# A change to a kernel

A Trainium2 kernel in Tile. Each change is traced through the code before it is run; then its result is given, and at the end why.

## The inputs

From the reference program:

~~~python
D_MODEL = 1024
BATCH = 1
SEQ = 512
DEPTH = 1
SSD_EXPAND = 2
D_INNER = SSD_EXPAND * D_MODEL
SSD_HEAD_DIM = 64
SSD_HEADS = D_INNER // SSD_HEAD_DIM
SSD_GROUPS = 4
SSD_HEADS_PER_GROUP = SSD_HEADS // SSD_GROUPS
D_STATE = 128
D_CONV = 5
SSD_CHUNK = 128
CONV_DIM = D_INNER + 2 * SSD_GROUPS * D_STATE
NORM_EPS = 1e-5
ATTN_HEAD_DIM = 64
DIL_PATTERNS = ((128, 1), (512, 4), (2048, 16))
N_PATTERNS = len(DIL_PATTERNS)
HEADS_PER_PATTERN = 4
ATTN_HEADS = N_PATTERNS * HEADS_PER_PATTERN
ATTN_WIDTH = ATTN_HEADS * ATTN_HEAD_DIM
ATTN_OUT_WIDTH = HEADS_PER_PATTERN * ATTN_HEAD_DIM
D_FF = 4 * D_MODEL
N_BRANCHES = 2
IN_SPLITS = (D_INNER, CONV_DIM, SSD_HEADS, SSD_HEADS, ATTN_WIDTH, ATTN_WIDTH, ATTN_WIDTH, N_BRANCHES * D_MODEL)
IN_COLS = sum(IN_SPLITS)
kernel_name = "hybrid_ssd_dilated_attn_gated_deepnorm"
_drawn_inputs = setup_inputs
def setup_inputs(seed: int = 0) -> dict:
    key = jax.random.key(seed)
    ks = jax.random.split(key, 24)
    beta = (8.0 * DEPTH) ** -0.25
    nrm = lambda k, shape: jax.random.normal(k, shape, dtype=jnp.float32)
    def dt_bias(k):
        dt = jnp.exp(jax.random.uniform(k, (SSD_HEADS,), minval=math.log(1e-3), maxval=math.log(1e-1)))
        return dt + jnp.log(-jnp.expm1(-dt))
    return {
        "x": nrm(ks[0], (BATCH, SEQ, D_MODEL)),
        "w_in": nrm(ks[1], (D_MODEL, IN_COLS)) * D_MODEL ** -0.5,
        "b_gate": 0.02 * nrm(ks[2], (N_BRANCHES * D_MODEL,)),
        "conv_w": nrm(ks[3], (D_CONV, CONV_DIM)) * D_CONV ** -0.5,
        "conv_b": 0.02 * nrm(ks[4], (CONV_DIM,)),
        "dt_bias_f": dt_bias(ks[5]),
        "dt_bias_b": dt_bias(ks[6]),
        "a_log_f": jnp.log(jax.random.uniform(ks[7], (SSD_HEADS,), minval=1.0, maxval=16.0)),
        "a_log_b": jnp.log(jax.random.uniform(ks[8], (SSD_HEADS,), minval=1.0, maxval=16.0)),
        "d_skip": 1.0 + 0.1 * nrm(ks[9], (SSD_HEADS,)),
        "ssd_norm_w": 1.0 + 0.1 * nrm(ks[10], (D_INNER,)),
        "w_proj_ssd": nrm(ks[11], (D_INNER, D_MODEL)) * D_INNER ** -0.5 * beta,
        "w_proj_attn": nrm(ks[12], (ATTN_OUT_WIDTH, D_MODEL)) * ATTN_OUT_WIDTH ** -0.5 * beta,
        "w_out": nrm(ks[13], (D_MODEL, D_MODEL)) * D_MODEL ** -0.5 * beta,
        "ln1_g": 1.0 + 0.1 * nrm(ks[14], (D_MODEL,)),
        "ln1_b": 0.02 * nrm(ks[15], (D_MODEL,)),
        "w_up": nrm(ks[16], (D_MODEL, D_FF)) * D_MODEL ** -0.5 * beta,
        "w_down": nrm(ks[17], (D_FF, D_MODEL)) * D_FF ** -0.5 * beta,
        "ln2_g": 1.0 + 0.1 * nrm(ks[18], (D_MODEL,)),
        "ln2_b": 0.02 * nrm(ks[19], (D_MODEL,)),
    }
def setup_inputs(seed=0):
    import zlib
    import numpy as np
    out = dict(_drawn_inputs(seed))
    spreads = {}
    factors = {'b_gate': 8.0,
     'conv_b': 8.0,
     'd_skip': 6.31,
     'ssd_norm_w': 3.61,
     'ln1_b': 2.86,
     'ln2_b': 2.859}
    for name, (base, spread) in spreads.items():
        noise = np.random.default_rng([zlib.crc32(name.encode()), seed]).standard_normal(out[name].shape)
        drawn = base * np.exp(spread * noise) if base else spread * noise
        out[name] = __import__('jax').numpy.asarray(drawn.astype(out[name].dtype))
    for name, factor in factors.items():
        out[name] = (out[name] * factor).astype(out[name].dtype)
    return out
~~~

## The kernel

This version passes the check below. Parts that the changes do not touch are left out, as marked.

~~~python
import math
from contextlib import ExitStack
import numpy as np
import concourse.bass as bass
import concourse.tile as tile
from concourse import mybir
from concourse._compat import with_exitstack
F32 = mybir.dt.float32
F32R = mybir.dt.float32r
AF = mybir.ActivationFunctionType
ALU = mybir.AluOpType
AX = mybir.AxisListType
P = 128
S = 512
D = 1024
KT = D // P
NCH = S // P
HEADS = 32
GROUPS = 4
HD = 64
EPS = 1e-5
ALPHA = 2.0 ** 0.25
NEG = -1e30
NU = 2
UP_ORDER = [range(8), [4, 5, 6, 7, 0, 1, 2, 3]]
DN_ORDER = [6, 7, 4, 5]
QT = 1.36
CS = 3
WARM = 9
PRIO = 100
TAIL = 4
QT = 1.36
QUOTA = [4, 4, 5, 15]
V_CW, V_CB, V_BG, V_DSK, V_NW = 0, 120, 144, 160, 176
def f32(ap):
    return ap.bitcast(F32)
@with_exitstack
def hybrid_layer_kernel(ctx: ExitStack, tc: tile.TileContext, t: dict, out: bass.AP):
    nc = tc.nc
    act, dve, pool, pe, dma = nc.scalar, nc.vector, nc.gpsimd, nc.tensor, nc.sync
    const = ctx.enter_context(tc.tile_pool(name="const", bufs=1))
    wp = ctx.enter_context(tc.tile_pool(name="wp", bufs=2))
    dram = ctx.enter_context(tc.tile_pool(name="dram", bufs=1, space=bass.MemoryType.DRAM))
    ident = const.tile([P, P], F32, name="ident")
    epsv = const.tile([P, 32], F32, name="epsv")
    pool.memset(epsv[:, 0:1], 4.0 * EPS)
    pool.memset(epsv[:, 1:2], EPS)
    dr_acr = dram.tile([64, S], F32, name="dr_acr")
    dr_ear = dram.tile([64, S], F32, name="dr_ear")
    dr_qk = dram.tile([12, P, S], F32, name="dr_qk")
    dr_v = dram.tile([S, 768], F32, name="dr_v")
    dr_gate = dram.tile([16, P, S], F32, name="dr_gate")
    dr_st = dram.tile([S, 8], F32, name="dr_st")
    dr_w0 = dram.tile([S, 4], F32, name="dr_w0")
    fillers = [("q", j) for j in range(6)] + [("k", j) for j in range(6)] + [("g", j) for j in range(16)]
    def col_tile(kind, j):
        base = {"z": 0, "x": 16, "B": 32, "C": 36, "q": 40, "k": 46, "g": 52}[kind]
        return t["w_in"][base + j]
    class Stream:
        def __init__(self):
            self.srcs, self.raw, self.hl, self.n, self.end = [], {}, {}, 0, None
        def add(self, ap, width=1024, hold=None):
            self.srcs.append((ap, width, hold))
        def load(self, i):
            if i < len(self.srcs) and i not in self.raw and (self.end is None or i < self.end):
                ap, width, hold = self.srcs[i]
                r = wp.tile([P, 1024], F32, name=f"wraw{i}", tag="wraw", bufs=3)
                if i:
                    dma.dma_start(r[:, :width], ap)
                else:
                    act.dma_start(r[:, :512], ap[:, :512])
                    dma.dma_start(r[:, 512:width], ap[:, 512:])
                self.raw[i] = r
        def prep(self, i):
            if i < len(self.srcs) and i not in self.hl and (self.end is None or i < self.end):
# ... lines 76 to 80 left out
                if hold:
                    h = held[hold[0]].tile([P, 1024], F32R, name=f"wh{i}", tag=f"h{hold[1]}", bufs=1)
                    l = held[hold[0]].tile([P, 1024], F32R, name=f"wl{i}", tag=f"l{hold[1]}", bufs=1)
                else:
                    h = wp.tile([P, 1024], F32R, name=f"wh{i}", tag="wh", bufs=2)
                    l = wp.tile([P, 1024], F32R, name=f"wl{i}", tag="wl", bufs=2)
                with tc.high_priority(PRIO):
# ... lines 88 to 90 left out
                    else:
# ... lines 92 to 94 left out
                        dve.tensor_sub(l[:, 512:width], r[:, 512:width], f32(h[:, 512:width]))
                self.hl[i] = (h, l)
        def get(self, ahead=1):
            i = self.n
            self.n += 1
            self.prep(i)
            for j in range(i, i + 4):
                self.load(j)
            for j in range(i + 1, i + 1 + ahead):
                self.prep(j)
            return self.hl.pop(i)
    held = {}
    ws = Stream()
    def quarters(ps, wh, wl, rs, late="w", first=True, last=True):
        sl = lambda w, k: w[:, k * P:(k + 1) * P]
        hh = [(sl(wh, k), rh) for k, (rh, rl) in enumerate(rs)]
        hl = [(sl(wh, k), rl) for k, (rh, rl) in enumerate(rs)]
        lh = [(sl(wl, k), rh) for k, (rh, rl) in enumerate(rs)]
        a, b = (hl, lh) if late == "w" else (lh, hl)
        seq = [p for pair in zip(hh, a) for p in pair] + b
        for n, (l, r) in enumerate(seq):
# ... lines 116 to 120 left out
    def mm3(ps, ls, rs, first=True, last=True, check=True):
        n = len(ls)
        for i, ((lh, ll), (rh, rl)) in enumerate(zip(ls, rs)):
            pe.matmul(ps, lh, rh, start=(first and i == 0), stop=False, skip_group_check=not check)
            pe.matmul(ps, lh, rl, start=False, stop=False, skip_group_check=not check)
            ins = pe.matmul(ps, ll, rh, start=False, stop=(last and i == n - 1), skip_group_check=not check)
        return ins
    edge = ctx.enter_context(tc.tile_pool(name="edge", bufs=1, side="right"))
    edge.tile([P, 56], F32, name="edge")
    yp_ctx = ExitStack()
    yp = yp_ctx.enter_context(tc.tile_pool(name="yp", bufs=1, side="right"))
    ys = [yp.tile([P, S], F32, name=f"y{j}", tag="y", bufs=17) for j in range(16)]
    ps_ctx = ExitStack()
    psp = ps_ctx.enter_context(tc.tile_pool(name="psp", bufs=2, space=bass.MemoryType.PSUM))
    def ps_tile(tag, name, bufs):
        return psp.tile([P, 512], F32, name=name, tag=tag, bufs=bufs)
    pa = ExitStack()
    cp = pa.enter_context(tc.tile_pool(name="cp", bufs=1))
    tri = cp.tile([P, 5, P], F32, name="tri")
    vec = cp.tile([P, 192], F32, name="vec")
    dtv = cp.tile([P, P], F32, name="dtv")
    t_le, t_ge, t_gt, t_lt, ones = (tri[:, i, :] for i in range(5))
    xp = pa.enter_context(tc.tile_pool(name="xp", bufs=1))
    sp = pa.enter_context(tc.tile_pool(name="sp", bufs=2))
# ... lines 145 to 167 left out
    xh = [xp.tile([P, S], F32R, name=f"xh{k}") for k in range(KT)]
    xl = [xp.tile([P, S], F32R, name=f"xl{k}") for k in range(KT)]
    xs_hl = list(zip(xh, xl))
    warm = sp.tile([P, S], mybir.dt.bfloat16, name="warm", tag="sq", bufs=2)
# ... lines 172 to 176 left out
    for k in range(KT):
        xr.append(sp.tile([P, S], F32, name=f"xr{k}", tag="x", bufs=8))
# ... lines 179 to 189 left out
    def split_x(k):
        if k < KT:
            with tc.high_priority(PRIO):
                for cs in ((slice(0, S),) if k else (slice(0, 256), slice(256, S))):
                    act.copy(xh[k][:, cs], xr[k][:, cs])
                dve.tensor_sub(xl[k], xr[k], f32(xh[k]))
    dve.tensor_scalar(vec[:, V_CW:V_DSK], vec[:, V_CW:V_DSK], 0.5, None, op0=ALU.mult)
    tok = cp.tile([P, NCH, P], F32, name="tok")
    acr = cp.tile([P, NCH, 64], F32, name="acr")
    wdec = cp.tile([P, NCH, 64], F32, name="wdec")
    etot = cp.tile([P, NCH, 64], F32, name="etot")
    def v_dt_stage():
# ... lines 202 to 207 left out
        for k in range(KT):
            wh, wl = ws.get()
            split_x(k + 2)
            for i in range(NCH):
# ... lines 212 to 220 left out
        na = sp.tile([P, 64], F32, name="na", tag="acc", bufs=2)
        act.activation(na, dtv[:, 64:128], AF.Exp)
        dve.tensor_scalar(na, na, -1.0, None, op0=ALU.mult)
        tl = lambda n: sp.tile([P, NCH, 64], F32, name="dt" + n, tag=n, bufs={"G1": 4, "U": 2, "sq": 2}.get(n, 1))
        xb, e, w1, d1 = tl("G1"), tl("G2"), tl("U"), tl("sq")
        for i in range(NCH):
            dve.tensor_add(xb[:, i, :], pd[i][:, 256:320], dtv[:, 0:64])
            vs = sp.tile([P, 2, S], F32, name=f"vs{i}", tag="be", bufs=2).rearrange("p a s -> p (a s)")
# ... lines 229 to 241 left out
    def cumsum_stage():
# ... lines 243 to 260 left out
        rows = sp.tile([64, S], F32, name="rows", tag="xw", bufs=1)
        act.copy(rows, pr[:64, :])
        dma.dma_start(dr_acr, rows)
        erows = sp.tile([64, S], F32, name="erows", tag="xwh", bufs=2)
# ... lines 265 to 267 left out
    def conv_silu(ps, ci, dst):
        w = lambda k: vec[:, V_CW + ci * 5 + k:V_CW + ci * 5 + k + 1]
        acc = sp.tile([P, S], F32, name=f"acc{ci}", tag="acc", bufs=2)
        act.activation(acc, ps, AF.Identity, bias=vec[:, V_CB + ci:V_CB + ci + 1], scale=w(2))
        for k, (o0, o1, i0, i1) in ((0, (2, S, 0, S - 2)), (1, (1, S, 0, S - 1)), (3, (0, S - 1, 1, S)), (4, (0, S - 2, 2, S))):
            dve.scalar_tensor_tensor(acc[:, o0:o1], ps[:, i0:i1], w(k), acc[:, o0:o1], op0=ALU.mult, op1=ALU.add)
        act.activation(dst, acc, AF.Tanh)
        dve.scalar_tensor_tensor(dst, dst, 1.0, acc, op0=ALU.add, op1=ALU.mult)
    def tile_task(kind, j):
        wh, wl = ws.get()
        ps = ps_tile("mm", f"ps_{kind}{j}", 3)
        yield from quarters(ps, wh, wl, xs_hl)
        evict(kind, j, ps)
        yield QT
    def evict(kind, j, ps):
        if kind == "x":
            dst = sp.tile([P, S], F32, name=f"x{j}", tag="x", bufs=8)
            conv_silu(ps, j, dst)
            fm["x", j] = dst
        elif kind in "BC":
            dst = sp.tile([P, S], F32, name=f"{kind}{j}", tag=kind, bufs=2)
# ... lines 289 to 294 left out
        elif kind == "g":
            st = xp.tile([P, S], F32, name=f"g{j}", tag="stage", bufs=2)
            act.activation(st, ps, AF.Tanh, scale=0.5, bias=vec[:, V_BG + j:V_BG + j + 1])
            dma.dma_start(dr_gate[j], st)
        else:
            st = xp.tile([P, S], F32, name=f"{kind}{j}", tag="stage", bufs=2)
# ... lines 301 to 307 left out
    def bg(seq):
        for k, j in seq:
            yield from tile_task(k, j)
    ch = lambda c: slice(c * P, (c + 1) * P)
    h3 = lambda ap: ap.rearrange("p (h d) -> p h d", h=8)
    tail = {}
    def norm(g):
        ps = ps_tile("tp", f"ps_ms{g}", 3)
        pe.matmul(ps, ones, tail[g], start=True, stop=True)
        rr = sp.tile([P, S], F32, name=f"rr{g}", tag="sq", bufs=2)
        act.activation(rr, ps, AF.Ln, bias=epsv[:, 0:1], scale=1.0 / 512.0)
        act.activation(rr, rr, AF.Exp, scale=-0.5)
        for j in range(4 * g, 4 * g + 4):
            dve.scalar_tensor_tensor(ys[j], ys[j], vec[:, V_NW + j:V_NW + j + 1], rr, op0=ALU.mult, op1=ALU.mult)
    def y_out(ys_):
        pys = []
        for n, (g, pr, xt, ms, sqs) in enumerate(ys_):
            py = ps_tile(*(("y", f"ps_y{4 * g + pr}", 2) if n < 2 else ("tp", f"ps_y{4 * g + pr}", 3)))
            for c in range(NCH):
                for hh in range(2):
                    hs = slice((pr * 2 + hh) * HD, (pr * 2 + hh + 1) * HD)
                    pe.matmul(py[hh * HD:(hh + 1) * HD, ch(c)], xt[c][:, hs], ms[hh][:, ch(c)], start=True, stop=True)
            pys.append(py)
        for (g, pr, xt, ms, sqs), py in zip(ys_, pys):
            j = 4 * g + pr
            dve.tensor_add(fm["x", j], fm["x", j], py)
    def gate(ys_):
        for g, pr, xt, ms, sqs in ys_:
            j = 4 * g + pr
            dve.tensor_mul(ys[j], ys[j], fm["x", j])
            sq = sp.tile([P, S], F32, name=f"sq{j}", tag="sq", bufs=2)
            act.activation(sq, ys[j], AF.Square)
            if pr:
                pool.tensor_add(sq, sq, sqs[-1])
            sqs.append(sq)
            tail[g] = sq
    late = [None]
    rows_of, be_of = {}, {}
    def load_rows(h):
        if h < HEADS:
            for d in range(2):
                rows_of[h, d] = sp.tile([P, S], F32, name=f"bc{h}_{d}", tag="bc", bufs=4)
                dma.dma_start(rows_of[h, d], dr_acr[d * 32 + h:d * 32 + h + 1, :].to_broadcast([P, S]))
    def load_be(j):
        if j < 16:
            be_of[j] = sp.tile([P, 2, S], F32, name=f"be{j}", tag="be", bufs=2)
            for hh in range(2):
                dma.dma_start(be_of[j][hh * HD:(hh + 1) * HD], dr_ear.rearrange("(d h) s -> h d s", d=2)[2 * j + hh:2 * j + hh + 1].to_broadcast([HD, 2, S]))
    def ssd(g):
        xs = [fm["x", 4 * g + j] for j in range(4)]
        B, C = fm["B", g], fm["C", g]
# ... lines 359 to 361 left out
        bth = sp.tile([P, S], F32R, name=f"bth{g}", tag="bth", bufs=1)
        btl = sp.tile([P, S], F32R, name=f"btl{g}", tag="btl", bufs=1)
# ... lines 364 to 369 left out
        for i, m in enumerate((t_le, t_ge)):
            cbm = sp.tile([P, NCH, P], F32, name=f"cb{i}_{g}", tag=f"cb{i}", bufs=1)
# ... lines 372 to 378 left out
        for c in range(NCH):
# ... lines 380 to 382 left out
            xtok = sp.tile([P, S], F32, name=f"xt{g}_{c}", tag="xt", bufs=4)
# ... lines 384 to 390 left out
        def weigh(i, d, c):
            hs = slice(d * 32 + g * 8, d * 32 + g * 8 + 8)
            xw = sp.tile([P, S], F32, name=f"xw{g}_{d}_{c}", tag="xw", bufs=1)
            dve.tensor_mul(h3(xw), h3(xt[c]), bc(wdec[:, c, hs]))
            xwh = sp.tile([P, S], F32R, name=f"xwh{g}_{d}_{c}", tag="xwh", bufs=2)
            xwl = sp.tile([P, S], F32R, name=f"xwl{g}_{d}_{c}", tag="xwl", bufs=2)
            ins = act.copy(xwh, xw)
            dve.tensor_sub(xwl, xw, f32(xwh))
            xws.append((xwh, xwl))
            return ins
        weigh(*steps[0])
        ready = late[0]
        for n, (i, d, c) in enumerate(steps):
# ... lines 404 to 410 left out
            pv = sp.tile([P, S], F32, name=f"pv{g}_{d}_{nx}", tag="pv", bufs=6)
# ... lines 412 to 422 left out
        def head(pr, hh):
            h = g * 8 + pr * 2 + hh
            bf, bb = rows_of.pop((h, 0)), rows_of.pop((h, 1))
            U = sp.tile([P, S], F32, name=f"U{h}", tag="U", bufs=2)
            tag, bufs = (("G1", 4), ("G1", 4), ("xwh", 2), ("xwl", 2))[pr]
            G1 = sp.tile([P, S], F32, name=f"G1_{h}", tag=tag, bufs=bufs)
# ... lines 429 to 439 left out
            else:
                G2 = sp.tile([P, S], F32, name=f"G2_{h}", tag="G2", bufs=1)
# ... lines 442 to 524 left out
    mx = mp.enter_context(tc.tile_pool(name="mx", bufs=1, reuse_waits="tile"))
    mixa = [mx.tile([P, S], F32, name=f"mixa{d}", tag="mix", bufs=9) for d in range(8)]
    mixl = []
    ath = [mx.tile([P, S], F32R, name=f"ath{i}") for i in range(2)]
    atl = [mx.tile([P, S], F32R, name=f"atl{i}") for i in range(2)]
    yhp = yp_ctx.enter_context(tc.tile_pool(name="yhp", bufs=1, side="right", reuse_waits="tile"))
    gp = yp_ctx.enter_context(tc.tile_pool(name="gp", bufs=2, side="right", reuse_waits="tile"))
    yh = [yhp.tile([P, S], F32R, name=f"yh{j}") for j in range(16)]
    yl = []
    for j in range(16):
        yl.append(yp.tile([P, S], F32R, name=f"yl{j}", tag="y", bufs=17))
# ... lines 536 to 539 left out
    ap = at_ctx.enter_context(tc.tile_pool(name="ap", bufs=1, reuse_waits="tile"))
    aq = at_ctx.enter_context(tc.tile_pool(name="aq", bufs=1, side="right", reuse_waits="tile"))
    def attention():
        vc = ap.tile([P, 4, 512], F32, name="vc")
        acs = [ap.tile([P, S], F32, name=f"ac{i}", tag="vf", bufs=2) for i in range(2)]
        v0 = ap.tile([P, 5, 256], F32, name="v0")
        qk, pt0 = {}, {}
        def tile_qk(n):
            qk[n] = [(ap if n % 2 else aq).tile([P, S], F32, name=f"{x}{n}", tag=f"{x}{n % 2}", bufs=1) for x in "qk"]
        def load_qk(n):
            dma.dma_start(qk[n][0], dr_qk[n])
            dma.dma_start(qk[n][1], dr_qk[6 + n])
        def tile_pt0(n):
            pt0[n // 4, n % 4] = ap.tile([P, 256], F32, name=f"pt0_{n // 4}{n % 4}")
# ... lines 554 to 558 left out
        b12 = ap.tile([P, 8, P], F32, name="b12")
        ptc = {(gg, jj): ap.tile([P, 4, P], F32, name=f"pt{gg}_{jj}") for gg in range(2) for jj in range(4)}
        tts = [ap.tile([P, 4, P], F32, name=f"tt{n}", tag="tt", bufs=3) for n in range(3)]
        st0 = ap.tile([P, NCH, 2, 4], F32, name="st0")
        stc = ap.tile([P, 2, 2, 4, 4], F32, name="stc")
        nm0 = ap.tile([P, NCH, 4], F32, name="nm0")
        nmc = ap.tile([P, 2, 4, 4], F32, name="nmc")
        s0 = ap.tile([P, 4, 2, 4], F32, name="s0")
        mxx = ap.tile([P, 4, 4], F32, name="mxx")
        wg = ap.tile([P, 3, 4, 4], F32, name="wg")
        td = ap.tile([P, 3, 4, 4], F32, name="td")
        w0 = ap.tile([P, NCH, 4], F32, name="w0")
        b0 = aq.tile([P, 4, 256], F32, name="b0")
# ... lines 572 to 574 left out
        load_qk(1)
        dma.dma_start(b12, t["bias12"])
        kr = [(max(0, P * b - 64), min(S, P * b + 192)) for b in range(NCH)]
        yield 4.0
        def pair_tiles(n, name):
            tag, bufs = (("tp", 3), ("y", 2))[n]
            return [ps_tile(tag, f"{name}_{hh}", bufs) for hh in range(2)]
# ... lines 582 to 610 left out
        for gg in range(2):
            for i in range(2):
# ... lines 613 to 622 left out
                for hh in range(2):
                    jj = i * 2 + hh
                    pt = ptc[gg, jj]
                    dve.tensor_add(pt, pss[hh].rearrange("p (r k) -> p r k", r=4), b12[:, gg * 4 + jj:gg * 4 + jj + 1, :].to_broadcast([P, 4, P]))
                    ms = stc[:, gg, 0, :, jj]
                    dve.reduce_max(ms, pt, axis=AX.X)
# ... lines 629 to 653 left out
        def tt_tile(name):
            nt[0] += 1
            n = nt[0] % 7
            if n < 4:
                return (aq, ap)[n // 2].tile([P, 4, P], F32, name=name, tag=("q0", "k0", "q1", "k1")[n], bufs=1)
            return ap.tile([P, 4, P], F32, name=name, tag="tt", bufs=3)
        def class_t(i, hh, gg):
            jj = 2 * i + hh
            pt = ptc[gg, jj]
            dve.tensor_mul(pt, pt, wg[:, 1 + gg, :, jj].unsqueeze(2).to_broadcast([P, 4, P]))
            ps = ps_tile("tp", f"ps_pt{gg}_{jj}", 3)
            for r in range(4):
                pe.transpose(ps[:, r * P:(r + 1) * P], pt[:, r, :], ident)
            tt = tt_tile(f"tt{gg}_{jj}")
            act.copy(tt.rearrange("p r q -> p (r q)"), ps)
            return tt
        def class_v(i, ptt):
            pcl[i] = ps_tile("y", f"ps_ac{i}", 2)
            for r in range(4):
                for gg in range(2):
                    for hh in range(2):
                        v = vc[:, r, (gg * 2 + i) * P + hh * HD:(gg * 2 + i) * P + (hh + 1) * HD]
                        pe.matmul(pcl[i][hh * HD:(hh + 1) * HD, r * P:(r + 1) * P], v, ptt[hh, gg][:, r, :], start=(gg == 0), stop=(gg == 1))
# ... lines 677 to 693 left out
        def near_v(i, b, tt):
            if b == 0:
                pn[i] = ps_tile("y", f"ps_an{i}", 2)
            for q, (c0, c1, ck) in enumerate(cuts[b]):
                for hh in range(2):
                    pr = slice(hh * HD, (hh + 1) * HD)
                    n = c1 - c0
                    pe.matmul(pn[i][pr, b * P:(b + 1) * P], v0[:n, ck, (2 * i + hh) * HD:(2 * i + hh + 1) * HD], tt[:n, q * 2 + hh, :], start=(q == 0), stop=(q == 1))
            if b == NCH - 1:
                merge(i)
        def merge(i):
            ac = acs[i]
            act.copy(ac.rearrange("p (i r) -> p i r", r=4), pcl[i].rearrange("p (r i) -> p i r", r=4))
            dve.tensor_add(ac, ac, pn[i])
            act.copy(ath[i], ac)
            dve.tensor_sub(atl[i], ac, f32(ath[i]))
        todo = []
        def later():
            while todo:
                todo.pop(0)()
# ... lines 714 to 729 left out
    def proj_a(d, i):
        wh, wl = ws.get()
        if i == 0:
            ps_a[d] = ps_tile("mm", f"ps_pa{d}", 3)
        ps = ps_a[d]
        yield from quarters(ps, wh, wl, y_hl[i * 8:i * 8 + 8], "y" if d == 0 else "w", i == 0, i == 1)
        if i == 1:
            ga = gp.tile([P, S], F32, name=f"ga{d}", tag="ga", bufs=3)
            dma.dma_start(ga, dr_gate[d])
            dve.scalar_tensor_tensor(mixa[d], ga, 1.0, ps, op0=ALU.add, op1=ALU.mult)
        yield QT
    def proj_b(d):
        wh, wl = wb[d // 4]
        o = (d % 4) * 2
        gb = gp.tile([P, S], F32, name=f"gb{d}", tag="ga", bufs=3)
        dma.dma_start(gb, dr_gate[8 + d])
        ps = ps_tile("tp", f"ps_pb{d}", 3)
        mm3(ps, [(wh[:, (o + k) * P:(o + k + 1) * P], wl[:, (o + k) * P:(o + k + 1) * P]) for k in range(2)], list(zip(ath, atl)))
        dve.scalar_tensor_tensor(gb, gb, 1.0, ps, op0=ALU.add, op1=ALU.mult)
        dve.tensor_add(gb, gb, mixa[d])
        mixl.append(mx.tile([P, S], F32R, name=f"mixl{d}", tag="mix", bufs=9))
        act.copy(mixh[d], gb)
        dve.tensor_sub(mixl[d], gb, f32(mixh[d]))
    def proj_bg(order):
        for d, i in order:
            yield from proj_a(d, i)
    with tc.manual_schedule(engines={mybir.EngineType.PE}):
        run(attention(), proj_bg(a_order[:12]), 73.0, 48 * QT)
    at_ctx.close()
    mh = mp.enter_context(tc.tile_pool(name="mh", bufs=1, reuse_waits="tile"))
    mixh = [mh.tile([P, S], F32R, name=f"mixh{d}") for d in range(8)]
    held["wo"] = mp.enter_context(tc.tile_pool(name="wop", bufs=1, reuse_waits="tile"))
    wb_ctx = ExitStack()
    held["wb"] = wb_ctx.enter_context(tc.tile_pool(name="wbp", bufs=1, reuse_waits="tile"))
    wb = [ws.get() for _ in range(2)]
    wo, wu = [], []
    for d, i, bs in ((6, 0, (0, 1)), (6, 1, (2, 3)), (7, 0, (4, 5)), (7, 1, (6, 7))):
        for _ in proj_a(d, i):
            pass
        wo.append(ws.get())
        for q in bs:
            proj_b(q)
    wb_ctx.close()
    yp_ctx.close()
    ps_ctx.close()
    lp = ctx.enter_context(tc.tile_pool(name="lp", bufs=1, side="right", reuse_waits="tile"))
    h1 = [lp.tile([P, D], F32, name=f"h1_{i}") for i in range(4)]
    st2 = [lp.tile([P, 3, 6], F32, name=f"st2_{i}") for i in range(4)]
    ht_ctx = ExitStack()
    hp = ht_ctx.enter_context(tc.tile_pool(name="hp", bufs=1, side="right", reuse_waits="tile"))
    ht = hp.tile([P, 2, KT, S], F32R, name="ht")
    hth, htl = ht[:, 0], ht[:, 1]
    hf_ctx = ExitStack()
    hf = hf_ctx.enter_context(tc.tile_pool(name="hf", bufs=1, side="right", reuse_waits="tile")).tile([P, KT, S], F32, name="hf")
    def load_ln(pool_, i):
        g = pool_.tile([P, 2, D], F32, name=f"ln{i}")
        dma.dma_start(g, t["ln"][2 * i:2 * i + 2].rearrange("(o a) d -> o a d", o=1).to_broadcast([P, 2, D]))
        return g
    def layer_norm(r, g, eps, tag):
        st = lp.tile([P, 2, 6], F32, name=f"st{tag}", tag="bst", bufs=2)
        mv = lp.tile([P, 32], F32, name=f"mv{tag}", tag="bmv", bufs=2)
        for i in range(2):
            dve.bn_stats(st[:, i, :], r[:, i * 512:(i + 1) * 512])
        dve.bn_aggr(mv[:, 0:2], st)
        act.activation(mv[:, 1:2], mv[:, 1:2], AF.Sqrt, bias=epsv[:, eps:eps + 1])
        dve.reciprocal(mv[:, 1:2], mv[:, 1:2])
        dve.scalar_tensor_tensor(r, r, mv[:, 0:1], g[:, 0, :], op0=ALU.subtract, op1=ALU.mult)
        dve.scalar_tensor_tensor(r, r, mv[:, 1:2], g[:, 1, :], op0=ALU.mult, op1=ALU.add)
    for b in range(NU, 4):
        ws.add(t["w_up"][b])
    ws.end = len(ws.srcs)
    for c in range(2):
        for i in DN_ORDER:
            ws.add(t["w_dn"][1, c, i], hold=("dn", i) if c else None)
    pw = ctx.enter_context(tc.tile_pool(name="pw", bufs=1, space=bass.MemoryType.PSUM, reuse_waits="tile"))
    def bank(n, name):
        return pw.tile([P, 512], F32, name=name, tag=f"b{n}", bufs=1)
    pso_b = [(6, 7), (5, 2), (3, 4), (0, 1)]
    pso_t = [bank(n, f"ps_o{n}") for n in range(8)]
    pso = [[pso_t[n] for n in b] for b in pso_b]
    def out_mm(i, k, wh, wl):
        ts_ = slice(i * P, (i + 1) * P)
        for c in range(2):
            cs = slice(c * 512, (c + 1) * 512)
            mm3(pso[i][c], [(mixh[k][:, ts_], mixl[k][:, ts_])], [(wh[:, cs], wl[:, cs])], first=(k == 0), last=(k == KT - 1))
    wu_ctx = ExitStack()
    held["wu"] = wu_ctx.enter_context(tc.tile_pool(name="wu", bufs=1, side="right", reuse_waits="tile"))
    for k in range(4):
        w = ws.get(2)
        if 0 < k <= NU:
            wu.append(ws.get(1))
        for i in range(4):
            out_mm(i, k, *w)
        if k == 0:
            g1 = load_ln(held["wu"], 0)
        dma.dma_start(h1[k], t["x"][k * P:(k + 1) * P, :])
    def out_tail(i):
        for k in range(4):
            out_mm(i, 4 + k, *wo[k])
            if i == 3 and k == 1:
                h1_transpose(1)
        for c in range(2):
            cs = slice(c * 512, (c + 1) * 512)
            dve.scalar_tensor_tensor(h1[i][:, cs], h1[i][:, cs], 2.0 * ALPHA, pso[i][c], op0=ALU.mult, op1=ALU.add)
        layer_norm(h1[i], g1, 0, f"a{i}")
    def h1_transpose(i):
        ts_ = slice(i * P, (i + 1) * P)
        for q in range(2):
            ps = bank(pso_b[i][q], f"ps_ht{i}{q}")
            for k in range(4):
                pe.transpose(ps[:, k * P:(k + 1) * P], h1[i][:, (q * 4 + k) * P:(q * 4 + k + 1) * P], ident)
            hs = hth[:, q * 4:q * 4 + 4, ts_]
            p3 = ps.rearrange("p (k s) -> p k s", k=4)
            act.copy(hs, p3)
            dve.tensor_sub(htl[:, q * 4:q * 4 + 4, ts_], p3, f32(hs))
            act.copy(hf[:, q * 4:q * 4 + 4, ts_], p3)
    ht_hl = [(hth[:, k, :], htl[:, k, :]) for k in range(KT)]
    pre = []
    def up_mm(ps, wh, wl, ts_):
        for _ in quarters(ps[:, ts_], wh, wl, [(h[:, ts_], l[:, ts_]) for h, l in ht_hl], "h"):
            pass
    def up_first(i):
        pre.append(bank((6, 7, 5, 2)[i], f"ps_u0_{i}"))
        up_mm(pre[i], *wu[i], slice(0, 256))
    out_tail(0)
    out_tail(1)
    out_tail(2)
    h1_transpose(0)
    out_tail(3)
    up_first(0)
    h1_transpose(2)
    up_first(1)
    h1_transpose(3)
    mp.close()
    fp = ctx.enter_context(tc.tile_pool(name="fp", bufs=1, reuse_waits="tile"))
    r2 = {}
    def up_block(ch, b):
        if b % 4 == 0:
            r2[ch, b // 4] = fp.tile([P, 4, S], F32, name=f"r{ch}_{b // 4}", tag=f"r{b // 4}", bufs=1 + b // 4)
        if ch == 0 and b < NU:
            ps = pre[b]
            up_mm(ps, *wu[b], slice(256, 512))
        else:
            ps = bank((0, 1)[b % 2], f"ps_u{ch}_{b}")
            up_mm(ps, *ws.get(), slice(0, 512))
        r = r2[ch, b // 4][:, b % 4, :]
        act.activation(r, ps, AF.Relu)
        act.activation(r, r, AF.Square)
    for b in range(NU):
        up_block(0, b)
    wu_ctx.close()
    LO, HI = slice(0, 256), slice(256, 512)
    mov = {"A11": (ht, 0, LO), "A12": (ht, 4, LO), "A22": (ht, 4, HI), "S3": (ht, 0, HI)}
    def act_split(name, src):
        if name == "S3":
            d = ht[:, :, 0:4, HI]
        else:
            d = fp.tile([P, 2, 4, 256], F32R, name=name)
            mov[name] = (d, 0, slice(0, 256))
        act.copy(d[:, 0], src)
        dve.tensor_sub(d[:, 1], src, f32(d[:, 0]))
    def act_sums():
        a11, a12, a21, a22 = hf[:, 0:4, LO], hf[:, 4:8, LO], hf[:, 0:4, HI], hf[:, 4:8, HI]
        dve.tensor_sub(a22, a21, a22)
        act_split("S1", a22)
        dve.tensor_sub(a21, a11, a21)
        dve.tensor_sub(a11, a22, a11)
        act_split("S2", a11)
        dve.tensor_add(a12, a12, a11)
        act_split("S4", a12)
        return a21
    PAIRS = [(0, 4), (0, 6)] + [(ch, b) for ch in range(1, 4) for b in (4, 6, 0, 2)]
    raw_w, op_w = {}, {}
    xw_ = {}
    def pair_load(n, j):
        if n < len(PAIRS):
            ch, b = PAIRS[n]
            raw_w[n, j] = wp.tile([P, 1024], F32, name=f"pr{n}_{j}", tag="wraw", bufs=3)
            dma.dma_start(raw_w[n, j], t["w_up"][ch * 8 + b + j])
    slot_n = [2]
    def slot(name):
        s_ = slot_n[0] % 3
        slot_n[0] += 1
        if s_ < 2:
            return [wp.tile([P, 1024], F32R, name=f"{name}{x}", tag=f"w{x}", bufs=2) for x in "hl"]
        return [fp.tile([P, 1024], F32R, name=f"{name}{x}", tag=f"x{x}", bufs=1) for x in "hl"]
    def wsplit(h, l, src):
        act.copy(h, src)
        dve.tensor_sub(l, src, f32(h))
    K0, K1 = slice(0, 512), slice(512, 1024)
    def pair_prep(n, e):
        if n >= len(PAIRS):
            return
        r0, r1 = raw_w[n, 0], raw_w.get((n, 1))
        if e == 0:
            h, l = slot(f"pa{n}")
            wsplit(h, l, r0)
            op_w[n, "B11"], op_w[n, "B21"] = (h, l, K0), (h, l, K1)
        elif e == 1:
            h, l = slot(f"pb{n}")
            dve.tensor_add(r0[:, K0], r0[:, K0], r1[:, K0])
            act.copy(h[:, K0], r0[:, K0])
            dve.tensor_add(r1[:, K0], r1[:, K0], r1[:, K1])
            dve.tensor_sub(l[:, K0], r0[:, K0], f32(h[:, K0]))
            dve.tensor_add(r0[:, K0], r0[:, K0], r1[:, K1])
            act.copy(h[:, K1], r0[:, K0])
            dve.tensor_add(r0[:, K1], r0[:, K1], r0[:, K0])
            dve.tensor_sub(l[:, K1], r0[:, K0], f32(h[:, K1]))
            op_w[n, "T1"], op_w[n, "T2"] = (h, l, K0), (h, l, K1)
        elif e == 2:
            h, l = slot(f"pc{n}")
            wsplit(h, l, r1)
            op_w[n, "T3"], op_w[n, "B22"] = (h, l, K0), (h, l, K1)
            pair_load(n + 1, 1)
        else:
            h, l = slot(f"pd{n}")
            wsplit(h[:, K0], l[:, K0], r0[:, K1])
            op_w[n, "T4"] = (h, l, K0)
            pair_load(n + 2, 0)
    def qmul(ps, a, n, w, first):
        src, k0, cs = mov[a]
        h, l, ws_ = op_w.pop((n, w))
        seq = [(h, x, k) for k in range(4) for x in range(2)] + [(l, 0, k) for k in range(4)]
        for i, (w_, x, k) in enumerate(seq):
            wk = slice(ws_.start + k * P, ws_.start + (k + 1) * P)
            pe.matmul(ps[:, LO], w_[:, wk], src[:, x, k0 + k, cs], start=(first and i == 0), stop=(i == 11), skip_group_check=not first)
    px = {}
    def half(n, f, cs):
        ch, b = PAIRS[n]
        b += f
        return r2[ch, b // 4][:, b % 4, cs]
    def temp(name):
        return fp.tile([P, 256], F32, name=name, tag=name[:2], bufs=1)
    def relu2(r):
        act.activation(r, r, AF.Relu)
        act.activation(r, r, AF.Square)
    def up_seg(n, seg):
        if not 0 <= n < len(PAIRS):
            return
        ch, b = PAIRS[n]
        if seg == 0:
            if b % 4 == 0:
                r2[ch, b // 4] = fp.tile([P, 4, S], F32, name=f"r{ch}_{b // 4}", tag=f"r{b // 4}", bufs=1 + b // 4)
            px[n] = [bank((6, 7)[n % 2], f"ps_x{n}"), None, None]
            x = px[n][0]
            qmul(x, "A11", n, "B11", True)
            px[n][1] = y = bank(5, f"ps_y{n}")
            qmul(y, "A12", n, "B21", True)
            v1 = temp(f"v1_{n}")
            act.copy(v1, x[:, LO])
            dve.tensor_add(half(n, 0, LO), y[:, LO], v1)
            act.activation(half(n, 0, LO), half(n, 0, LO), AF.Relu)
        elif seg == 1:
            px[n][2] = z = bank(2, f"ps_z{n}")
            x = px[n][0]
            qmul(z, "S1", n, "T1", True)
            qmul(x, "S2", n, "T2", False)
            v5, v2 = temp(f"v5_{n}"), temp(f"v2_{n}")
            act.copy(v5, z[:, LO])
            act.activation(v2, x[:, LO], AF.Copy, scale=-1.0)
            px[n] += [v5, v2]
        elif seg == 2:
            x, _, z, v5, v2 = px[n]
            if ch:
                qmul(x, "S3", n, "T3", False)
            qmul(z, "S4", n, "B22", False)
            if not ch:
                qmul(x, "S3", n, "T3", False)
            dve.scalar_tensor_tensor(half(n, 1, HI), x[:, LO], -1.0, v5, op0=ALU.mult, op1=ALU.add)
            dve.tensor_add(half(n, 1, LO), z[:, LO], v2)
            relu2(half(n, 1, slice(0, S)))
        else:
            x = px.pop(n)[0]
            qmul(x, "A22", n, "T4", False)
            act.activation(half(n, 0, HI), x[:, LO], AF.Relu)
            act.activation(half(n, 0, slice(0, S)), half(n, 0, slice(0, S)), AF.Square)
    wq_ctx = ExitStack()
    quarter = {}
    SLOTS = [dict(B11=0, B12=1, B22=2, B21=3), dict(B11=2, B12=1, B21=0, B22=3), dict(B11=3, B12=1, B21=2, B22=0)]
    def load_quarter(ch, name):
        if ch < 3:
            half_, c = int(name[1]) - 1, int(name[2]) - 1
            q = qp.tile([P, 2, 1024], F32, name=f"wq{ch}_{name}", tag=f"wq{SLOTS[ch][name]}", bufs=1)
            for j in range(2):
                dma.dma_start(q[:, j, :], t["w_dn"][ch // 2, c, (ch % 2) * 4 + half_ * 2 + j])
            quarter[ch, name] = q
    SEQ = [1, 5, 6, 3, 7, 2, 4]
    def acts(ch):
        return r2[ch, 0][:, :, LO], r2[ch, 1][:, :, LO], r2[ch, 0][:, :, HI], r2[ch, 1][:, :, HI]
    def operands(ch, p):
        a11, a12, a21, a22 = acts(ch)
        b11, b12, b21, b22 = [quarter[ch, x] for x in ("B11", "B12", "B21", "B22")]
        return {1: (a11, b11), 5: (a21, b11), 6: (a21, b11), 3: (a21, b22), 7: (a11, b12), 2: (a12, b21), 4: (a22, b11)}[p]
    def sums(ch, p):
        a11, a12, a21, a22 = acts(ch)
        b11, b12, b21, b22 = [quarter[ch, x] for x in ("B11", "B12", "B21", "B22")]
        if p == 1:
            pool.dma_start(b11, b12, accum_op=ALU.add)
            dve.tensor_sub(a21, a21, a22)
        elif p == 5:
            pool.dma_start(b11, b22, accum_op=ALU.add)
            pool.dma_start(b12, b22, accum_op=ALU.add)
            dve.tensor_sub(a21, a21, a11)
        elif p == 6:
            pool.dma_start(b11, b21, accum_op=ALU.add)
            dve.scalar_tensor_tensor(a11, a21, -1.0, a22, op0=ALU.mult, op1=ALU.subtract)
            dve.tensor_add(a21, a12, a21)
        load = {3: "B11", 7: "B12", 2: "B22", 4: "B21"}.get(p)
        if load:
            load_quarter(ch + 1, load)
    def split(ch, p):
        a, w = operands(ch, p)
        ah = fp.tile([P, 4, 256], F32R, name=f"ah{ch}{p}", tag="ah", bufs=2)
        al = fp.tile([P, 4, 256], F32R, name=f"al{ch}{p}", tag="al", bufs=2)
        act.copy(ah, a)
        dve.tensor_sub(al, a, f32(ah))
        wc = []
        for j in range(2):
            h = qp.tile([P, 1024], F32R, name=f"ch{ch}{p}{j}", tag="ch", bufs=2)
            l = qp.tile([P, 1024], F32R, name=f"cl{ch}{p}{j}", tag="cl", bufs=2)
            act.copy(h, w[:, j, :])
            dve.tensor_sub(l, w[:, j, :], f32(h))
            wc.append((h, l))
        return ah, al, wc
    def prepare(ch, n):
        if n == 7:
            ch, n = ch + 1, 0
        if ch == 3:
            return None
        ops = split(ch, SEQ[n])
        sums(ch, SEQ[n])
        return ops
    BANKS = {"X": (0, 1), "Z": (3, 4)}
    chain = {}
    OUTS = {1: ("X", (0, 0, 1)), 5: ("Z", (1, 1, 1)), 6: ("X", (0, 1, -1)), 3: ("Z", (0, 1, 1)), 7: ("X", (1, 1, -1)), 2: ("Z", (0, 0, 1)), 4: ("X", (1, 0, 1))}
    touched = set()
    def product(ch, p, ops):
        ah, al, wc = ops
        name, (rows, c, sign) = OUTS[p]
        first = p in (1, 5, 2)
        if first:
            chain[name] = [bank(n, f"ps_p{name}{ch}{p}_{n}") for n in BANKS[name]]
        pss = chain[name]
        for j in range(2):
            for q in range(2):
                ts_ = slice(q * P, (q + 1) * P)
                for kk in range(2):
                    ws_ = slice(kk * 512, kk * 512 + 512)
                    k = 2 * j + kk
                    mm3(pss[q], [(ah[:, k, ts_], al[:, k, ts_])], [(wc[j][0][:, ws_], wc[j][1][:, ws_])], first=(first and k == 0), last=(k == 3), check=first)
            if j == 0:
                yield
        op = ALU.add if sign > 0 else ALU.subtract
        for q, ps in enumerate(pss):
            h = h1[rows * 2 + q][:, c * 512:(c + 1) * 512]
            if (rows, c, q) in touched:
                dve.tensor_tensor(h, h, ps, op=op)
            else:
                touched.add((rows, c, q))
                dve.scalar_tensor_tensor(h, h, ALPHA, ps, op0=ALU.mult, op1=op)
    for b in range(NU, 4):
        up_block(0, b)
        if b == 2:
            s3 = act_sums()
            pair_load(0, 0)
            pair_load(0, 1)
    pair_load(1, 0)
    pair_prep(0, 0)
    pair_prep(0, 1)
    act_split("S3", s3)
    hf_ctx.close()
    qp = wq_ctx.enter_context(tc.tile_pool(name="qp", bufs=1, side="right", reuse_waits="tile"))
    load_quarter(0, "B11")
    load_quarter(0, "B12")
    with tc.manual_schedule(engines={mybir.EngineType.PE}):
        up_seg(0, 0)
        pair_prep(0, 2)
        up_seg(0, 1)
        pair_prep(0, 3)
        pair_prep(1, 0)
        up_seg(0, 2)
        up_seg(1, 0)
        pair_prep(1, 1)
        up_seg(0, 3)
        load_quarter(0, "B22")
        load_quarter(0, "B21")
        pair_prep(1, 2)
        up_seg(1, 1)
        pair_prep(1, 3)
        ops = split(0, SEQ[0])
        pair_prep(2, 0)
        up_seg(1, 2)
        up_seg(2, 0)
        pair_prep(2, 1)
        up_seg(1, 3)
        sums(0, SEQ[0])
    def down_next(c, n):
        return product(c, SEQ[n], ops)
    with tc.manual_schedule(engines={mybir.EngineType.PE}):
        for c in range(3):
            for q in range(4):
                n = c * 4 + q + 2
                if q:
                    up_seg(n - 1, 3)
                if n > 2:
                    up_seg(n, 0)
                pair_prep(n, 2)
                if q == 0:
                    up_seg(n, 1)
                    pair_prep(n, 3)
                pr = product(c, SEQ[2 * q], ops)
                next(pr)
                if q:
                    up_seg(n, 1)
                    pair_prep(n, 3)
                for _ in pr:
                    pass
                if q < 3:
                    ops = prepare(c, 2 * q + 1)
                pair_prep(n + 1, 0)
                up_seg(n, 2)
                if q < 3:
                    for _ in product(c, SEQ[2 * q + 1], ops):
                        pass
                    ops = prepare(c, 2 * q + 2)
                else:
                    if c == 2:
                        ws.end = None
                        ws.prep(ws.n)
                        ws.load(ws.n + 1)
                        ws.load(ws.n + 2)
                    up_seg(n, 3)
                    ops = prepare(c, 7)
                pair_prep(n + 1, 1)
    wq_ctx.close()
    ht_ctx.close()
    dn = held["dn"] = ctx.enter_context(tc.tile_pool(name="dn", bufs=1, side="right", reuse_waits="tile"))
    g2 = load_ln(dn, 1)
    ff = {}
    def split_pair(n):
        i = DN_ORDER[n] - 4
        src = r2[3, i // 2][:, (i % 2) * 2:(i % 2) * 2 + 2, :]
        if n % 2:
            fh = fp.tile([P, 2, S], F32R, name=f"fh{n}", tag="ah", bufs=2)
            fl = fp.tile([P, 2, S], F32R, name=f"fl{n}", tag="al", bufs=2)
        else:
            hl = fp.tile([P, 4, S], F32R, name=f"fhl{n}", tag="r1", bufs=2)
            fh, fl = hl[:, 0:2, :], hl[:, 2:4, :]
        act.copy(fh, src)
        dve.tensor_sub(fl, src, f32(fh))
        ff[n] = (fh, fl)
    def ln_half(i, c, mv):
        cs = slice(c * 512, (c + 1) * 512)
        dve.scalar_tensor_tensor(h1[i][:, cs], h1[i][:, cs], mv[:, 0:1], g2[:, 0, cs], op0=ALU.subtract, op1=ALU.mult)
        dve.scalar_tensor_tensor(h1[i][:, cs], h1[i][:, cs], mv[:, 1:2], g2[:, 1, cs], op0=ALU.mult, op1=ALU.add)
        dma.dma_start(out[i * P:(i + 1) * P, cs], h1[i][:, cs])
    def down_mm(ps, i, n, w, q, width):
        ts_ = slice(i * P, (i + 1) * P)
        for kk in range(2):
            ws_ = slice(kk * 512 + q * width, kk * 512 + (q + 1) * width)
            mm3(ps[:, :width], [(ff[n][0][:, kk, ts_], ff[n][1][:, kk, ts_])], [(w[0][:, ws_], w[1][:, ws_])], first=(n == 0 and kk == 0), last=(n == 3 and kk == 1))
    def add_out(ps, i, col, width, slot):
        hs = slice(col, col + width)
        dve.tensor_add(h1[i][:, hs], h1[i][:, hs], ps[:, :width])
        dve.bn_stats(st2[i][:, slot, :], h1[i][:, hs])
    for n in range(4):
        split_pair(n)
    pss = [bank(n, f"ps_d0_{n}") for n in (3, 4, 5, 2)]
    for n in range(4):
        w = ws.get()
        for i in range(4):
            down_mm(pss[i], i, n, w, 0, 512)
    wt = [ws.get() for _ in range(4)]
    for i in range(4):
        add_out(pss[i], i, 0, 512, 0)
    for i in range(4):
        parts = 2 if i == 3 else 1
        for q in range(parts):
            ps = bank((0, 1, 6, 7, 3)[i + q], f"ps_d1_{i}{q}")
            for n in range(4):
                down_mm(ps, i, n, wt[n], q, 512 // parts)
            add_out(ps, i, 512 + q * 256, 512 // parts, 1 + q)
        mv = lp.tile([P, 32], F32, name=f"mvb{i}", tag="bmv", bufs=2)
        dve.bn_aggr(mv[:, 0:2], st2[i][:, :1 + parts, :])
        act.activation(mv[:, 1:2], mv[:, 1:2], AF.Sqrt, bias=epsv[:, 1:2])
        dve.reciprocal(mv[:, 1:2], mv[:, 1:2])
        ln_half(i, 0, mv)
        ln_half(i, 1, mv)
def _constants():
    i = np.arange(P)
    le = (i[:, None] <= i[None, :]).astype(np.float32)
    ge, gt, lt = le.T, 1.0 - le, 1.0 - le.T
    tri = np.stack([np.eye(P), le, ge, gt, lt, np.ones((P, P))], axis=1).astype(np.float32)
    slopes = (2.0 ** (-8.0 * np.arange(1, 13) / 12)).astype(np.float32)
    d0 = np.abs(np.arange(256)[None, :] - 64 - i[:, None])
    b0 = np.where(d0[:, None, :] <= 64, -slopes[None, :4, None] * d0[:, None, :].astype(np.float32), NEG)
    dc = np.abs(i[:, None] - i[None, :])
    b1 = np.where(dc[:, None, :] <= 64, -slopes[None, 4:8, None] * (4 * dc)[:, None, :].astype(np.float32), NEG)
    ok2 = (i[:, None] % 4 == i[None, :] % 4)[:, None, :]
    b2 = np.where(ok2, -slopes[None, 8:12, None] * (4 * dc)[:, None, :].astype(np.float32), NEG)
    return tri, b0.astype(np.float32), np.concatenate([b1, b2], axis=1).astype(np.float32)
def _layout(a):
    c = np.ascontiguousarray
    def cols(w):
        k, n = w.shape
        return c(w.reshape(k // P, P, n // P, P).transpose(2, 1, 0, 3)).reshape(n // P, P, k)
    x = a["x"][0]
    w = a["w_in"]
    o = {}
    o["x"] = c(x)
    o["xT"] = c(x.T.reshape(KT, P, S).transpose(1, 0, 2))
    o["w_in"] = cols(np.concatenate([w[:, :5120], w[:, 5184:6720], w[:, 7488:]], axis=1))
    o["w_vd"] = c(np.concatenate([w[:, 6976:7488], w[:, 6720:6976], w[:, 5120:5184]], axis=1)).reshape(KT, P, 832)
    pp = lambda v: v.reshape(-1, P).T
    cw = a["conv_w"].T.reshape(24, P, 5).transpose(1, 0, 2).reshape(P, 120)
    dsk = np.repeat(a["d_skip"], HD)
    o["vec"] = c(np.concatenate([cw, pp(a["conv_b"]), pp(a["b_gate"]), pp(dsk), pp(a["ssd_norm_w"])], axis=1))
    o["dtv"] = c(np.concatenate([a["dt_bias_f"], a["dt_bias_b"], a["a_log_f"], a["a_log_b"]])).reshape(1, P)
    o["w_ps"] = c(cols(a["w_proj_ssd"]).reshape(8, P, 2, D).transpose(0, 2, 1, 3))
    o["w_pa"] = c(cols(a["w_proj_attn"]).reshape(2, 4, P, 256).transpose(0, 2, 1, 3)).reshape(2, P, 1024)
    o["w_out"] = c(a["w_out"].reshape(KT, P, D))
    o["w_up"] = cols(a["w_up"])
    o["w_dn"] = c(a["w_down"].reshape(2, 8, 2, P, 2, 512).transpose(0, 4, 1, 3, 2, 5)).reshape(2, 2, 8, P, 1024)
    o["ln"] = c(np.stack([a["ln1_g"], a["ln1_b"], a["ln2_g"], a["ln2_b"]]))
    o["tri"], o["bias0"], o["bias12"] = _constants()
    return o
def kernel(**inputs):
    import concourse.bacc as _bacc
    from concourse.bass_utils import run_bass_kernel_spmd as _run
    nc = _bacc.Bacc("TRN2", target_bir_lowering=False, num_devices=1)
    arrays, aps = {}, {}
    for name, a in _layout({k: np.asarray(v) for k, v in inputs.items()}).items():
        arrays[f"in_{name}_dram"] = a
        aps[name] = nc.dram_tensor(f"in_{name}_dram", a.shape, mybir.dt.from_np(a.dtype), kind="ExternalInput").ap()
    out = nc.dram_tensor("out_0_dram", (S, D), F32, kind="ExternalOutput").ap()
    with tile.TileContext(nc) as tc:
        hybrid_layer_kernel(tc, aps, out)
    r = _run(nc, [arrays], core_ids=[0])
    return np.asarray(r.results[0]["out_0_dram"]).reshape(1, S, D)
~~~

## The check

Each version is built for the chip and then run in the instruction-level simulator with its race detector on. The run must end, and the outputs must be finite and agree with the reference within bounds. A version can fail by a data race, a semaphore race, a deadlock, NaN or inf, wrong values, a read of memory that it has not written, or a refusal by the build. The simulator fills memory that was never written with NaN and refuses most reads of bytes that still belong to an earlier tile. Tile gives a tile its slot at its first write; tiles of one tag take their slots in the order in which the code first writes them, while other ready work may be reordered; a deadlock over slots is found when the kernel is built.

## Change 1, to the kernel above

~~~diff
--- before.py
+++ after.py
@@ -907,7 +907,13 @@
             raw_w[n, j] = wp.tile([P, 1024], F32, name=f"pr{n}_{j}", tag="wraw", bufs=3)
             dma.dma_start(raw_w[n, j], t["w_up"][ch * 8 + b + j])
     slot_n = [2]
+    LENT = {"pc0": 1, "pa2": 2, "pb2": 3}
     def slot(name):
+        if name in LENT:
+            both = qp.tile([P, 2, 1024], F32R, name=name, tag=f"wq{LENT[name]}", bufs=1)
+            return both[:, 0, :], both[:, 1, :]
+        if name in ("pa1", "pb1"):
+            return [qp.tile([P, 1024], F32R, name=f"{name}{x}", tag=f"c{x}", bufs=2) for x in "hl"]
         s_ = slot_n[0] % 3
         slot_n[0] += 1
         if s_ < 2:
@@ -1100,7 +1106,6 @@
     hf_ctx.close()
     qp = wq_ctx.enter_context(tc.tile_pool(name="qp", bufs=1, side="right", reuse_waits="tile"))
     load_quarter(0, "B11")
-    load_quarter(0, "B12")
     with tc.manual_schedule(engines={mybir.EngineType.PE}):
         up_seg(0, 0)
         pair_prep(0, 2)
@@ -1110,6 +1115,7 @@
         up_seg(0, 2)
         up_seg(1, 0)
         pair_prep(1, 1)
+        load_quarter(0, "B12")
         up_seg(0, 3)
         load_quarter(0, "B22")
         load_quarter(0, "B21")
~~~

### Trace

1. The diff, in order.
 - Hunk 1 adds `LENT = {"pc0": 1, "pa2": 2, "pb2": 3}` and two early returns in `slot`. `pc0`, `pa2` and `pb2` become `[P, 2, 1024]` F32R tiles in `qp` tags `wq1`, `wq2`, `wq3` (bufs=1). `pa1` and `pb1` become tiles in `qp` tags `ch`/`cl` (bufs=2). These names no longer advance `slot_n`.
 - Hunk 2 removes the early `load_quarter(0, "B12")`.
 - Hunk 3 puts that load after `pair_prep(1, 1)`, before `up_seg(0, 3)`.

2. Sizes and operands. A quarter tile is 2 × 1024 × 4 = 8192 bytes per partition, and so is a lent tile; `ch`/`cl` tiles are `[P, 1024]` F32R in both uses. No tag grows. `both[:, 0, :]` is a 1024-column view, and `wsplit`, `f32(h)` and `h[:, K0]` accept views, as `wsplit(h[:, K0], ...)` already shows. Engines and memories are unchanged (ACT/DVE write SBUF, PE reads it). `qp` exists before `pc0`: `pa0` and `pb0` are prepared earlier, but neither is in `LENT` nor in the second list, so `qp` is not touched too early.

3. Rotation of the remaining slots. `slot_n` starts at 2: `pa0` takes 2 (`x`), `pb0` 0 (`w`), `pd0` 4%3=1 (`w`), `pc1` 5%3=2 (`x`), `pd1` 6%3=0 (`w`), `pc2` 7%3=1 (`w`), `pd2` 8%3=2 (`x`). `pc1` follows `pa0` in `x`, whose last reads are in `up_seg(0, 0)`, earlier on PE. `pd1` follows `pb0`, read in `up_seg(0, 1)`. These hand-overs look backwards, so they can be met.

4. `wq1`: does `pc0` collide with B12? `pair_prep(0, 2)` writes `pc0`; its `T3` and `B22` operands are consumed by `up_seg(0, 2)`. Only afterwards is `load_quarter(0, "B12")` traced, so the DMA waits for matmuls already earlier in PE order. B12's first data read is `sums(0, 1)`, at `pool.dma_start(b11, b12, accum_op=ALU.add)`, after the load. `quarter[0, "B12"]` is in the dictionary before `operands` looks it up in `split(0, SEQ[0])`.

5. `ch`/`cl`: `pa1` and `pb1` take the two buffers. `pa1` is consumed in `up_seg(1, 0)`, `pb1` in `up_seg(1, 1)`. `split(0, 1)` then allocates `ch010` and `ch011`, after both in the code. Each waits for earlier PE work only.

6. `wq2`: which tile comes first there? `SLOTS[0]` is `B11=0, B12=1, B22=2, B21=3`. The code runs `load_quarter(0, "B22")` and `load_quarter(0, "B21")` right after `up_seg(0, 3)`. `pair_prep(2, 0)`, which requests `slot("pa2")`, comes later, after `split(0, SEQ[0])`. Hence B22 owns the single `wq2` buffer when `pa2` is first written, and `pa2` needs B22's release, which depends on all of B22's accessors.

7. B22's accessors after its load: `sums(0, 5)` adds it into B11 and B12, from `prepare(0, 1)` in the loop at c=0, q=0. `split(0, 3)` reads it as the weight `b22`, from `prepare(0, 3)` at q=1. Does anything let those run before `pa2`? `split(0, 5)` and onward need `ch`/`cl` buffers, both held by `split(0, 1)` until `product(0, 1)` has read them. `product(0, 1)` is on PE at c=0, q=0.

8. PE order: both blocks use `tc.manual_schedule(engines={mybir.EngineType.PE})`, which fixes the order only inside each block; in the second, `up_seg(2, 1)` comes before `product(0, 1)` and adds into `x`, the bank that `up_seg(2, 0)` starts. `up_seg(2, 0)` sits in the first block, before `product(0, 1)`. It runs `qmul(x, "A11", 2, "B11", True)` on `op_w[2, "B11"]`, which is `pa2`. The cycle is therefore: `pa2` waits for B22's release; the release waits for `split(0, 3)`; its `ch` buffers wait for `product(0, 1)`, through the intervening products; that waits on PE behind `up_seg(2, 0)`, which waits for `pa2`. Freedom on ACT, DVE or DMA breaks no link.

9. `wq3` likewise: `pb2` comes after B21, whose readers are `sums(0, 6)` and `split(0, 2)`. `up_seg(2, 1)` needs `pb2` before `next(pr)` of `product(0, 1)`. This is a second closed cycle.

10. Lines left out (`prep`, `quarters` and others) do not carry these waits. No race or stale read comes earlier, because the slot wait itself cannot be met. Steps 6 to 8 give a certain circular wait over slots, expected to be found at build time.

Verdict before the run: it deadlocks (chance of passing: 4 in 100).

### Result

The version deadlocked.

~~~text
DeadlockException: Deadlock detected!
Tile pa2_6839 (needed by I-6840, InstTensorCopy from kernel.py::923) is waiting for a slot of tag 'wq2' of pool 'qp' (bufs=1); all of that tag's slots are held by wq0_B22_6780.
Tile pr3_1_6933 (needed by I-6934, InstDMACopy from kernel.py::908) is waiting for a slot of tag 'wraw' of pool 'wp' (bufs=3); all of that tag's slots are held by pr2_0_6689, pr2_1_6790, pr3_0_6825.
Tile wq1_B12_7294 (needed by I-7295, InstDMACopy from kernel.py::1020) is waiting for a slot of tag 'wq1' of pool 'qp' (bufs=1); all of that tag's slots are held by wq0_B12_6763.
Tile wq1_B21_7506 (needed by I-7507, InstDMACopy from kernel.py::1020) is waiting for a slot of tag 'wq0' of pool 'qp' (bufs=1); all of that tag's slots are held by wq0_B11_6615.
Tile ch050_7002 (needed by I-7004, InstTensorCopy from kernel.py::1056) is waiting for a slot of tag 'ch' of pool 'qp' (bufs=2); all of that tag's slots are held by ch010_6831, ch011_6835.
If the tiles on a line above must be live at the same time, raise bufs= for their tag or give some of them another tag.
  line 1271, in kernel: with tile.TileContext(nc) as tc:
~~~

## Trying a fix

Steps 6 to 8 found it: `pa2` waits for `wq2` (bufs=1), held by `wq0_B22`; `ch050` waiting on `ch010`, `ch011` closes the circle. Step 9 gives the twin for `pb2`. B22 and B21 must load after their lent tiles are read, with their early dictionary lookups tolerated.

~~~diff
--- before.py
+++ after.py
@@ -1025,9 +1025,9 @@
     def operands(ch, p):
         a11, a12, a21, a22 = acts(ch)
-        b11, b12, b21, b22 = [quarter[ch, x] for x in ("B11", "B12", "B21", "B22")]
+        b11, b12, b21, b22 = [quarter.get((ch, x)) for x in ("B11", "B12", "B21", "B22")]
         return {1: (a11, b11), 5: (a21, b11), 6: (a21, b11), 3: (a21, b22), 7: (a11, b12), 2: (a12, b21), 4: (a22, b11)}[p]
     def sums(ch, p):
         a11, a12, a21, a22 = acts(ch)
-        b11, b12, b21, b22 = [quarter[ch, x] for x in ("B11", "B12", "B21", "B22")]
+        b11, b12, b21, b22 = [quarter.get((ch, x)) for x in ("B11", "B12", "B21", "B22")]
         if p == 1:
             pool.dma_start(b11, b12, accum_op=ALU.add)
@@ -1118,6 +1118,4 @@
         load_quarter(0, "B12")
         up_seg(0, 3)
-        load_quarter(0, "B22")
-        load_quarter(0, "B21")
         pair_prep(1, 2)
         up_seg(1, 1)
@@ -1127,4 +1125,5 @@
         up_seg(1, 2)
         up_seg(2, 0)
+        load_quarter(0, "B22")
         pair_prep(2, 1)
         up_seg(1, 3)
@@ -1143,4 +1142,6 @@
                 if q == 0:
                     up_seg(n, 1)
+                    if c == 0:
+                        load_quarter(0, "B21")
                     pair_prep(n, 3)
                 pr = product(c, SEQ[2 * q], ops)
~~~

`pa2` and `pb2` now get empty slots, and B22 and B21 wait only for `up_seg(2, 0)` and `up_seg(2, 1)`, both ahead of `product(0, 1)` on PE. The first `split` and `sums` use only B11 and B12, so a missing entry is harmless there; both loads precede `prepare(0, 1)`. No pool grows. The remaining risk is a fault in the shared slots that the deadlock hid, since the shifted `slot_n` rotation has never run; its hand-overs all look backwards. Chance of passing: 87 in 100.

The patched version passed the check.

The run confirms that the patched version builds and passes with the lent tiles kept; it was not run on a chip. The patch cures the fault for the check. It gives up the early loads of B22 and B21, which now wait for `up_seg(2, 0)` and `up_seg(2, 1)`, and the lookup error for a missing quarter. The B22 and B21 moves were not tested separately.

## Why change 1 failed

The deciding rule is the check's statement that tiles of one tag are first written in the order in which the code writes them. The one-slot tags and the PE order under `manual_schedule` come from the code.

Before the change, the `wq` tags held only quarters, and the pair operands had slots in `wp` and `fp`. So no pair operand that PE needs before `product(0, 1)` could wait for a quarter read after it.

On a chip. The build stops while the instructions are being ordered, so no program exists and nothing reaches a chip.

The trace in hindsight. The forecast was right. Steps 6 to 8 decided it, and they hold. The rotation in step 3, recounted, holds.

Step 9's second circle, `pb2` behind B21 on `wq3`, follows from the code but is not in the message. Likely the `dve.tensor_add` into `r0` before `pb2`'s first write was itself held, since the `pa2` copy reads `r0`. The patched version does not have this circle, since B21 is loaded after `up_seg(2, 1)`.

The pass supports the closings of steps 2 to 5, whose lent tiles stay in the patched version. No verdict rested on a left-out line.

To carry over. When a change lends a one-slot tag to a second tile, list the tag's first writes in code order, and check that every reader of the earlier tile can run before the later tile's consumer in the fixed PE order.
